# A change to a kernel

A Trainium2 kernel in Tile. Each change is traced through the code before it is run; then its result is given, and at the end why.

## The inputs

From the reference program:

~~~python
D_MODEL = 1024
BATCH = 1
SEQ = 1024
DEPTH = 1
D_MIX = D_MODEL
GROUP_WIDTH = D_MIX // 4
POOL_WINDOWS = (2, 4, 8, 16)
POOL_GROUP = GROUP_WIDTH // len(POOL_WINDOWS)
SCONV_K = 3
SSD_D_INNER = GROUP_WIDTH
SSD_HEAD_DIM = 64
SSD_HEADS = SSD_D_INNER // SSD_HEAD_DIM
SSD_GROUPS = 2
SSD_STATE = 128
SSD_CONV_K = 4
SSD_CHUNK = 128
SSD_CONV_DIM = SSD_D_INNER + 2 * SSD_GROUPS * SSD_STATE
S5_WIDTH = GROUP_WIDTH
S5_GROUP = 16
S5_GROUPS = S5_WIDTH // S5_GROUP
S5_STATE = 64
MLP_HIDDEN = 4 * D_MODEL
EPS = 1e-6
IN_SPLITS = (GROUP_WIDTH,
             GROUP_WIDTH, GROUP_WIDTH, GROUP_WIDTH,
             SSD_D_INNER, SSD_CONV_DIM, SSD_HEADS,
             S5_WIDTH)
D_IN_PROJ = sum(IN_SPLITS)
IN_SPLIT_IDX = tuple(int(v) for v in np.cumsum(IN_SPLITS)[:-1])
kernel_name = "hymba_style_pool_conv_ssd_s5_hybrid"
f32 = jnp.float32
_first_inputs = setup_inputs
_narrow_inputs = setup_inputs
~~~

The reference program's inputs, by name, type and shape:

~~~text
x: float32 [1, 1024, 1024]
c: float32 [1, 1024]
norm_mix_w: float32 [1, 1024]
norm_mlp_w: float32 [1, 1024]
ada_w: float32 [1, 1024, 6144]
ada_b: float32 [1, 6144]
w_in: float32 [1, 1024, 2308]
pool_w: float32 [1, 4, 64, 64]
pool_scale: float32 [1, 256]
sconv_w: float32 [1, 3, 256]
ssd_conv_w: float32 [1, 4, 768]
ssd_conv_b: float32 [1, 768]
ssd_dt_bias: float32 [1, 4]
ssd_a_log: float32 [1, 4]
ssd_d: float32 [1, 4]
s5_a_re: float32 [1, 16, 64]
s5_a_im: float32 [1, 16, 64]
s5_log_step: float32 [1, 16]
s5_b_re: float32 [1, 16, 64, 16]
s5_b_im: float32 [1, 16, 64, 16]
s5_c_re: float32 [1, 16, 16, 64]
s5_c_im: float32 [1, 16, 16, 64]
s5_d: float32 [1, 256]
s5_glu_w: float32 [1, 256, 256]
s5_glu_b: float32 [1, 256]
branch_norm_w: float32 [1, 1024]
w_out: float32 [1, 1024, 1024]
mlp_w1: float32 [1, 1024, 4096]
mlp_w2: float32 [1, 4096, 1024]
final_norm_w: float32 [1024]
~~~

## The kernel

This version passes the check below. Parts that the changes do not touch are left out, as marked.

~~~python
import math
from contextlib import ExitStack
import numpy as np
import concourse.bass as bass
import concourse.tile as tile
from concourse import mybir
from concourse._compat import with_exitstack
F32 = mybir.dt.float32
F32R = mybir.dt.float32r
BF16 = mybir.dt.bfloat16
I32 = mybir.dt.int32
AF = mybir.ActivationFunctionType
ALU = mybir.AluOpType
ADD, SUB, MUL = ALU.add, ALU.subtract, ALU.mult
D = 1024
S = 1024
NB = 8
P = 128
EPS = 1e-6
MAGIC = 12582912.0
LOG2E = 1.4426950408889634
LN2_HI = 0.693145751953125
LN2_LO = math.log(2.0) - LN2_HI
TWO_PI = 2.0 * math.pi
PI_1 = 6.28125
PI_2 = 0.001934051513671875
PI_3 = TWO_PI - PI_1 - PI_2
# ... lines 28 to 38 stand in the diff
for _k, _w in _PK:
    _OFF[_k] = (_n, _w)
# ... lines 41 to 47 stand in the diff
    const = ctx.enter_context(tc.tile_pool(name="const", bufs=1))
    sm = ctx.enter_context(tc.tile_pool(name="sm", bufs=1))
    gp = ctx.enter_context(tc.tile_pool(name="gp", bufs=1))
    wp = ctx.enter_context(tc.tile_pool(name="wp", bufs=1))
    pp = ctx.enter_context(tc.tile_pool(name="pp", bufs=4, space=bass.MemoryType.PSUM))
    dr = ctx.enter_context(tc.tile_pool(name="dr", bufs=1, space=bass.MemoryType.DRAM))
    def gran(name, dt=F32, tag="m"):
        return gp.tile([P, 1024], dt, tag=tag, name=name, bufs=BUFS[tag])
    def half(name, dt=F32, tag="s"):
        return gp.tile([P, 512], dt, tag=tag, name=name, bufs=BUFS[tag])
    def bank(name, tag="ms"):
        return pp.tile([P, 512], F32, tag=tag, name=name)
    def small(name, w):
        return sm.tile([P, w], F32, tag=name, name=name)
    def f(t):
        return t.bitcast(F32)
    def tap(name, ap):
        if dbg is not None and name in dbg:
            SY.dma_start(out=dbg[name], in_=ap)
    H = (slice(0, 512), slice(512, 1024))
    pkt = const.tile([P, NPK], F32, tag="pkt", name="pkt")
    def pv(name, lo=0, hi=None):
        o, w = _OFF[name]
# ... lines 71 to 77 stand in the diff
    xt = [gran(f"x{tb}", tag="x") for tb in range(NB)]
    def load_x(tbs):
        for tb in tbs:
            SY.dma_start(out=xt[tb], in_=x[tb * P:(tb + 1) * P, :])
    load_x(range(4))
    def load_w(src, name):
        t = wp.tile([P, 1024], F32, tag="ws", name=f"ws_{name}", bufs=2)
        SY.dma_start(out=t, in_=src)
        return t
    def split_w(t, name):
        hi = wp.tile([P, 1024], F32R, tag="wh", name=f"wh_{name}", bufs=4)
        lo = wp.tile([P, 1024], F32R, tag="wl", name=f"wl_{name}", bufs=4)
        with tc.high_priority():
# ... lines 91 to 151 stand in the diff
        assert arena["o"] <= arena["t"].shape[1]
        return arena["t"][:, o:o + w]
    def tt(a, b, op, o=None, eng=None):
        if o is None:
            o = tmp(a.shape[1])
        (eng or V).tensor_tensor(out=o, in0=a, in1=b, op=op)
        return o
    def tsc(a, s1, op0, s2=None, op1=None, o=None):
        if o is None:
            o = tmp(a.shape[1])
        if op1 is None:
            V.tensor_scalar(out=o, in0=a, scalar1=s1, scalar2=None, op0=op0)
# ... lines 164 to 166 left out
    def stt(a, s, b, op0, op1, o=None):
        if o is None:
            o = tmp(a.shape[1])
        V.scalar_tensor_tensor(out=o, in0=a, scalar=s, in1=b, op0=op0, op1=op1)
        return o
    def exp_parts(z):
        n = z.shape[1]
        zc = tsc(z, -87.0, ALU.max, 88.0, ALU.min)
        kf = tsc(zc, LOG2E, MUL, MAGIC, ADD)
        kf = tsc(kf, MAGIC, SUB, o=kf)
# ... lines 177 to 179 left out
        for q in (720.0, 120.0, 24.0, 6.0, 2.0, 1.0):
            stt(p, 1.0 / q, r, ADD, MUL, o=p)
        _cnt[0] += 1
        ki = sm.tile([P, n], I32, tag=f"ti{_cnt[0]}", name=f"ti{_cnt[0]}")
        V.tensor_scalar(out=ki, in0=kf, scalar1=127.0, scalar2=8388608.0, op0=ADD, op1=MUL)
        tk = ki.bitcast(F32)
        return tk, tt(p, tk, MUL)
    prm = {}
    def s5_small():
        R = prm
        new_arena("s5ar", 1024)
        o = _OFF["lst"][0]
        tk, pt = exp_parts(pkt[:, o:o + 12])
        ex = tt(tk, pt, ADD)
        step = ex[:, 0:8]
        R["aexp"] = small("aexp", 4)
        V.tensor_copy(out=R["aexp"], in_=ex[:, 8:12])
        are, aim = pv("are"), pv("aim")
        z = tt(are, step, MUL)
        tk, pt = exp_parts(z)
        mag = tt(tk, pt, ADD)
        mm1 = stt(tk, -1.0, pt, ADD, ADD)
        th = tt(aim, step, MUL)
        kf = tsc(th, 1.0 / TWO_PI, MUL, MAGIC, ADD)
        kf = tsc(kf, MAGIC, SUB, o=kf)
        r = stt(kf, -PI_1, th, MUL, ADD)
# ... lines 206 to 227 left out
        V.reciprocal(out=rden, in_=den)
# ... lines 229 to 236 left out
        V.tensor_copy(out=Lr[:, 8:16], in_=lre)
        V.tensor_copy(out=Li[:, 8:16], in_=lim)
# ... lines 239 to 257 left out
        for _ in range(3):
# ... lines 259 to 271 left out
        def powers(c1, s1, top, nm):
            c_, s_ = small(f"{nm}c", 8 * top), small(f"{nm}s", 8 * top)
            c3, s3 = (t.rearrange("p (q c) -> p q c", q=8) for t in (c_, s_))
            ta, tb = tmp(4 * top), tmp(4 * top)
            V.memset(c3[:, :, 0:1], 1.0)
            V.memset(s3[:, :, 0:1], 0.0)
            V.tensor_copy(out=c3[:, :, 1:2], in_=c1.unsqueeze(2))
            V.tensor_copy(out=s3[:, :, 1:2], in_=s1.unsqueeze(2))
            n = 2
            while n < top:
# ... lines 282 to 284 left out
                a3, b3 = (t[:, 0:8 * w].rearrange("p (q c) -> p q c", q=8) for t in (ta, tb))
                bc = lambda t: t[:, :, n:n + 1].to_broadcast([P, 8, w])
                x0, y0 = c3[:, :, 1:n], s3[:, :, 1:n]
                tt(x0, bc(c3), MUL, o=a3)
                tt(y0, bc(s3), MUL, o=b3)
                tt(a3, b3, SUB, o=c3[:, :, n + 1:2 * n])
                tt(x0, bc(s3), MUL, o=a3)
# ... lines 292 to 295 left out
        def square(c_, s_, co, so):
            stt(s_, 2.0, c_, MUL, MUL, o=so)
            stt(s_, -2.0, s_, MUL, MUL, o=co)
            tsc(co, 1.0, ADD, o=co)
            unit(co, so)
        R["elo"] = powers(c1, s1, 16, "elo")
        c16, s16 = tmp(8), tmp(8)
# ... lines 303 to 308 stand in the diff
    for b in range(2):
        G.dma_start(out=kpad[b][:, :, 0:112], in_=zt[0:32, 0:448].rearrange("p (q t) -> p q t", q=4))
    def s5_large(b):
        (Lr, Li), (fre, fim) = prm["L"], prm["f"]
        q0 = 4 * b
        ar, bd = half(f"s5ar{b}"), half(f"s5bd{b}")
        bbr, bbi, t1, t2, ncim = (ar[:, i * 64:(i + 1) * 64] for i in range(5))
        bdr, bdi = bd[:, 0:128], bd[:, 128:256]
        pq = lambda name: pv(name, q0 * 16, q0 * 16 + 64)
        r3 = lambda t: t.rearrange("p (q h) -> p q h", q=4)
        bq = lambda a: a[:, q0:q0 + 4].unsqueeze(2).to_broadcast([P, 4, 16])
        V.tensor_scalar(out=ncim, in0=pq("cim"), scalar1=-1.0, scalar2=None, op0=MUL)
        V.memset(bd[:, 0:256], 0.0)
        for o, x1, y1, x2, y2, op in ((bbr, fre, "bre", fim, "bim", SUB), (bbi, fre, "bim", fim, "bre", ADD)):
# ... lines 323 to 325 left out
        for o, src in ((bdr, bbr), (bdi, bbi)):
            o4 = o.rearrange("p (q g h) -> p q g h", q=4, g=2)
            for g2 in range(2):
                s_ = slice(64 * g2, 64 * g2 + 64)
                V.tensor_copy(out=o4[s_, :, g2, :], in_=r3(src)[s_])
        Lb = lambda t, lo: (t[:, lo * 8:lo * 8 + 64].rearrange("p (m q) -> p q m", m=8)[:, q0:q0 + 4, :]
                            .unsqueeze(3).to_broadcast([P, 4, 8, 16]))
        Bb = lambda a: r3(a).unsqueeze(2).to_broadcast([P, 4, 8, 16])
# ... lines 334 to 336 left out
        for nm, p1, p2, op in (("r", Lr, Li, SUB), ("i", Li, Lr, ADD)):
# ... lines 338 to 349 left out
        tt(Bb(ncim), Lb(Li, 1), MUL, o=g4(gb_))
        tt(ga, gb_, ADD, o=CPr)
        tt(Bb(ncim), Lb(Lr, 1), MUL, o=g4(ga))
        tt(Bb(pq("cre")), Lb(Li, 1), MUL, o=g4(gb_))
        tt(ga, gb_, SUB, o=CPi)
        kal = half(f"kal{b}")
        ps = bank(f"kps{b}")
# ... lines 357 to 364 left out
        A.copy(out=kal[0:32, :], in_=ps[0:32, :])
        k3 = kal.rearrange("p (q t) -> p q t", q=4)
        V.tensor_tensor(out=k3[0:32, :, 0:16], in0=k3[0:32, :, 0:16], in1=r3(pq("dmat"))[0:32], op=ADD)
        T = []
        SY.dma_start(out=kpad[b][:, :, 112:240], in_=k3[0:32])
        kp = kpad[b]
        for g2 in range(2):
            t = half(f"toep{g2}{b}", tag="t")
            src = bass.AP(tensor=kp.tensor, offset=kp[g2 * 16:g2 * 16 + 16].offset,
# ... lines 374 to 377 left out
        lo = [t[:, q0:q0 + 4, :].unsqueeze(2).to_broadcast([P, 4, 8, 16]) for t in prm["elo"]]
        hi = [t[:, q0:q0 + 4, :].unsqueeze(3).to_broadcast([P, 4, 8, 16]) for t in prm["ehi"]]
        tt(lo[0], hi[0], MUL, o=g4(ga))
        tt(lo[1], hi[1], MUL, o=g4(gb_))
        tt(ga, gb_, SUB, o=ct)
        tt(lo[0], hi[1], MUL, o=g4(ga))
        tt(lo[1], hi[0], MUL, o=g4(gb_))
        tt(ga, gb_, ADD, o=st)
        return WT, (CPr, CPi), T, (ct, st)
    def s5_half(b, tables, Vb, GT):
# ... lines 388 to 405 left out
        tt(pr, ct, MUL, o=t1)
        tt(pi, st, MUL, o=t2)
        tt(t1, t2, ADD, o=Zr)
        tt(pi, ct, MUL, o=t1)
        tt(pr, st, MUL, o=t2)
        tt(t1, t2, SUB, o=Zi)
# ... lines 412 to 418 left out
        for xx, a, c_, op in ((X[0], ct, st, SUB), (X[1], st, ct, ADD)):
# ... lines 420 to 422 left out
            last = V.tensor_tensor(out=q3(xx)[:, :, 1:128], in0=q3(t1)[:, :, 0:127], in1=q3(t2)[:, :, 0:127], op=op)
# ... lines 424 to 426 left out
        for g2 in range(2):
            ps = bank(f"s5y{b}{g2}")
            s_ = slice(64 * g2, 64 * g2 + 64)
# ... lines 430 to 443 left out
        for h in range(2):
            ps = bank(f"s5gp{b}{h}")
            for i4 in range(4):
                i = h * 4 + i4
                PE.transpose(ps[:, i4 * P:(i4 + 1) * P], Gs[:, i * P:(i + 1) * P], ident)
            A.copy(out=gt3[:, h * 4:(h + 1) * 4, :], in_=ps.rearrange("p (i c) -> p i c", i=4))
        return last
    def s5_glu(GT):
        ys = []
        hb = small("hglub", 2)
        glw = half("glw")
        SY.dma_start(out=glw, in_=w_gl)
        A.mul(out=hb, in_=pv("glub"), mul=0.5)
        for h in range(2):
            for mb in range(2):
                ps = bank(f"glu{mb}{h}")
                for k in range(2):
                    PE.matmul(ps, glw[:, k * 256 + mb * P:k * 256 + (mb + 1) * P], GT[k][:, H[h]],
                              start=(k == 0), stop=(k == 1))
                th = half(f"ydt{mb}{h}")
                A.activation(out=th, in_=ps, func=AF.Tanh, scale=0.25, bias=hb[:, mb:mb + 1])
                ys.append(th)
        for h in range(2):
            for mb in range(2):
                g = GT[mb][:, H[h]]
                V.scalar_tensor_tensor(out=g, in0=ys[2 * h + mb], scalar=1.0, in1=g, op0=ADD, op1=MUL)
        return [[t[:, H[h]] for h in range(2)] for t in GT]
    def proj_mm(ps, hi, lo, ub, lb, ks, halves, first, last):
        for w_, u_, a, b in ((hi, ub, True, False), (hi, lb, False, False), (lo, ub, False, True)):
            for h in halves:
                PE.matmul(ps[h], w_[:, ks], u_[:, H[h]], start=(a and first), stop=(b and last))
    between = [(s_, j) for s_ in (4, 3, 5) for j in range(NB)]
    def ada_some(n):
        for s_, j in between[:n]:
            ada_block(s_, j, load_w(adaT[s_ * 8 + j], f"ada{s_}_{j}"))
        del between[:n]
    def proj(m, nm):
        hi, lo = split_w(load_w(w_in[m], nm), nm)
        ps = [bank(f"pj{nm}{h}", "pj") for h in range(2)]
# ... lines 483 to 517 stand in the diff
            V.tensor_tensor(out=t, in0=f(uh[k]), in1=f(ul[k]), op=ADD)
            SY.dma_start(out=dbg["uT"][k], in_=t)
    cvwh, cvbh = small("cvwh", 24), small("cvbh", 6)
# ... lines 521 to 541 stand in the diff
    dts = small("dts", 32)
    dtd = dr.tile([S, 4], F32, tag="dtd", name="dtd")
    uh8 = [t.rearrange("p (c j) -> p j c", j=8) for t in uh]
    ul8 = [t.rearrange("p (c j) -> p j c", j=8) for t in ul]
    for j in range(8):
        ps = bank(f"s5p{j}", "pj")
        o = ps[:, 0:NS]
        for k in range(NB):
            wh, wl = (t[:, (k % 3) * NS:(k % 3 + 1) * NS] for t in s5w[k // 3])
            PE.matmul(o, uh8[k][:, j], wh, start=(k == 0), stop=False)
            PE.matmul(o, uh8[k][:, j], wl, start=False, stop=False)
            PE.matmul(o, ul8[k][:, j], wh, start=False, stop=(k == NB - 1))
        m = 7 - j
        for b in range(2):
            v4 = Vt[b].rearrange("p (g m h) -> p g m h", g=8, m=8)
            A.copy(out=v4[:, :, m, :], in_=ps[:, b * P:(b + 1) * P].rearrange("p (g h) -> p g h", g=8))
        A.copy(out=dts[:, j * 4:(j + 1) * 4], in_=ps[:, 256:260])
    G.dma_start(out=dtd.rearrange("(c j) h -> c (j h)", j=8), in_=dts)
    dtr = small("dtr", 32)
    G.dma_start(out=dtr.rearrange("p (q h) -> p q h", q=8), in_=dtd.rearrange("(q l) h -> l q h", q=8))
    GT = Vt
    tables = s5_large(0)
    arena["o"] = 0
    r8 = lambda t: t.rearrange("p (q h) -> p q h", q=8)
    hb8 = lambda t: t.unsqueeze(1).to_broadcast([P, 8, 4])
    dtx = tmp(32)
    tt(r8(dtr), hb8(pv("dtb")), ADD, o=r8(dtx))
    nab = stt(dtx, -1.0, dtx, MUL, ALU.min)
    tk, pt = exp_parts(nab)
    ex = tt(tk, pt, ADD)
    sden = tsc(ex, 2.0, ADD)
    V.reciprocal(out=sden, in_=sden)
    sv = tt(ex, sden, MUL)
# ... lines 575 to 580 left out
    dt = stt(p_, 2.0, rl, MUL, ADD, small("dt", 32))
    adt = tmp(32)
    V.scalar_tensor_tensor(out=r8(adt), in0=r8(dt), scalar=-1.0, in1=hb8(prm["aexp"]), op0=MUL, op1=MUL)
    ah = sm.tile([P, 32], F32R, tag="adth", name="adth")
    al = sm.tile([P, 32], F32R, tag="adtl", name="adtl")
    V.tensor_copy(out=ah, in_=adt)
    V.tensor_tensor(out=al, in0=adt, in1=f(ah), op=SUB)
# ... lines 588 to 590 left out
    ngb = const.tile([P, P], BF16, tag="ngb", name="ngb")
    A.activation(out=mgr, in_=pv("mle"), func=AF.Copy, scale=-1.0, bias=1.0)
    A.copy(out=oner, in_=one)
    onr = oner.to_broadcast([P, P])
    A.activation(out=mgb, in_=pv("mle"), func=AF.Copy, scale=-1.0, bias=1.0)
    A.activation(out=ngb, in_=ident, func=AF.Copy, scale=NEG)
    last = s5_half(0, tables, Vt[0], GT[0])
# ... lines 598 to 606 stand in the diff
    for t2_ in range(4):
        ps = bank(f"zp{t2_}", "pj")
        for e in range(2):
            o = ps[:, e * 256:(e + 1) * 256]
            ts_ = slice((2 * t2_ + e) * P, (2 * t2_ + e + 1) * P)
            for k in range(NB):
                wh, wl = (t[:, (k % 4) * 256:(k % 4 + 1) * 256] for t in zw[k // 4])
                PE.matmul(o, uh[k][:, ts_], wh, start=(k == 0), stop=False)
                PE.matmul(o, uh[k][:, ts_], wl, start=False, stop=False)
                PE.matmul(o, ul[k][:, ts_], wh, start=False, stop=(k == NB - 1))
        t = sz[t2_ // 2][:, H[t2_ % 2]]
        A.activation(out=t, in_=ps, func=AF.Tanh, scale=0.5)
        V.scalar_tensor_tensor(out=t, in0=t, scalar=1.0, in1=ps, op0=ADD, op1=MUL)
    def row_of(s_, nm):
        col = small(f"{nm}c", 8)
        tt(mod[:, s_ * 8:s_ * 8 + 8], pv("ada_b", s_ * 8, s_ * 8 + 8), ADD, o=col)
        row = gran(nm, tag="g5")
        for h in range(2):
            ps = bank(f"{nm}{h}")
            for j in range(4):
                PE.matmul(ps[:, j * P:(j + 1) * P], col[:, h * 4 + j:h * 4 + j + 1].to_broadcast([P, P]), ident,
                          start=True, stop=True)
            A.copy(out=row[:, H[h]], in_=ps)
        return row
    g1row = row_of(2, "g1row")
    ps = bank("sfx")
    for o, l_ in ((ps[:, 0:32], mgr), (ps[:, 32:64], onr)):
        PE.matmul(o, l_, ah, start=True, stop=False)
        PE.matmul(o, l_, al, start=False, stop=True)
    sfx = small("sfxe", 64)
    A.activation(out=sfx, in_=ps[:, 0:64], func=AF.Exp)
    cdec = sfx[:, 32:64]
    dtdte = tt(dt, sfx[:, 0:32], MUL, small("dtdte", 32))
    yc = xsT
    carry = small("carry", 256)
    h4 = lambda t: t.rearrange("p (g h l) -> p g h l", g=2, h=2)
    h64 = lambda t: t.rearrange("p (h e) -> p h e", h=4)
    for q in range(8):
        cs = slice(q * P, (q + 1) * P)
        qh = slice(q * 4, (q + 1) * 4)
        b64 = lambda t: t[:, qh].unsqueeze(2).to_broadcast([P, 4, 64])
        mb = pv("mle").unsqueeze(1).to_broadcast([P, 4, P])
# ... lines 649 to 656 stand in the diff
        PE.matmul(psd, mgr, R_[1], start=False, stop=False)
        PE.matmul(psd, ngb, mgb.unsqueeze(1).to_broadcast([P, 4, P]), start=False, stop=True)
        dec, E = half(f"dec{q}"), half(f"E{q}")
        A.activation(out=dec, in_=psd, func=AF.Exp)
        for g in range(2):
            PE.matmul(pss[:, g * P:(g + 1) * P], BT[g][:, cs], CT[g][:, cs], start=True, stop=True)
            PE.transpose(pst[:, g * P:(g + 1) * P], xsT[g][:, cs], ident)
            PE.transpose(pst[:, 256 + g * P:256 + (g + 1) * P], BT[g][:, cs], ident)
        tt(h4(dec), pss[:, 0:256].rearrange("p (g l) -> p g l", g=2).unsqueeze(2).to_broadcast([P, 2, 2, P]), MUL,
           o=h4(dec))
        xx, btk = half(f"xx{q}"), half(f"btk{q}")
# ... lines 668 to 671 left out
        tt(h64(pst[:, 0:256]), pv("ssdr").unsqueeze(2).to_broadcast([P, 4, 64]), MUL, o=h64(yv))
        if q < 7:
            A.copy(out=btk, in_=pst[:, 256:512])
        if q > 0:
# ... lines 676 to 678 left out
            for g in range(2):
                e2 = E[:, g * 256:(g + 1) * 256].rearrange("p (h l) -> p h l", h=2)
                tt(e2, CT[g][:, cs].unsqueeze(1).to_broadcast([P, 2, P]), MUL, o=e2)
        psy = bank(f"sy{q}")
        for hd in range(4):
# ... lines 684 to 687 left out
        if q < 7:
# ... lines 689 to 691 left out
            if q == 0:
                A.copy(out=carry, in_=pss[:, 256:512])
# ... lines 694 to 698 left out
        ss = stat(f"ssc{q}")
        A.activation(out=xdt, in_=yv, func=AF.Square, accum_out=ss)
        r = rstd_of(ss, 1.0 / 256, 4.0 * EPS, f"rsc{q}")
        V.tensor_scalar(out=yv, in0=yv, scalar1=r, scalar2=None, op0=MUL)
        for g in range(2):
            PE.transpose(psy[:, 256 + g * P:256 + (g + 1) * P], yv[:, g * P:(g + 1) * P], ident)
            A.copy(out=yc[g][:, cs], in_=psy[:, 256 + g * P:256 + (g + 1) * P])
    def norm_of(grp, y, eps, tag):
        ps = bank(f"bss{grp}", "pj")
        sq = [gran(f"sq{grp}{b}", tag=tag) for b in range(2)]
        for h in range(2):
            for b in range(2):
                A.activation(out=sq[b][:, H[h]], in_=y[b][h], func=AF.Square)
            tt(sq[0][:, H[h]], sq[1][:, H[h]], ADD, o=sq[0][:, H[h]])
        for tb in range(NB):
            PE.matmul(ps[:, tb:tb + 1], sq[0][:, tb * P:(tb + 1) * P], one, start=True, stop=True)
        r = small(f"br{grp}", 8)
        V.tensor_scalar(out=r, in0=ps[:, 0:8], scalar1=1.0 / 256, scalar2=eps, op0=MUL, op1=ADD)
# ... lines 717 to 727 stand in the diff
        def slide(o, i_, n, lo, hi):
            A.copy(out=o[lo:hi, 0:n], in_=i_[lo:hi, 0:n])
            tt(i_[lo:hi, n:], i_[lo:hi, :S - n], ADD, o=o[lo:hi, n:])
        if b == 0:
            slide(w_, v, 1, 0, 64)
            slide(t, v, 1, 64, 128)
            slide(w_, t, 2, 64, 128)
        else:
# ... lines 736 to 739 left out
            A.copy(out=w_[0:64, :], in_=t[0:64, :])
        tt(w_[:, 0:16], pv("corr", b * 16, b * 16 + 16), MUL, o=w_[:, 0:16])
        V.scalar_tensor_tensor(out=w_, in0=w_, scalar=pv("winv", b, b + 1), in1=v, op0=MUL, op1=SUB)
        return w_
    def pool_mix(b, w_):
        y = [half(f"ya{b}{h}", tag="t") for h in range(2)]
        for h in range(2):
            ps = bank(f"pm{b}{h}", "pj")
            PE.matmul(ps, plw[:, b * P:(b + 1) * P], w_[:, H[h]], start=True, stop=True)
            A.activation(out=y[h], in_=ps, func=AF.Copy, scale=pv("psc", b, b + 1))
        ya.append(y)
    yb = []
    def gated(b):
        qv, cv = gran(f"gq{b}"), gran(f"gv{b}")
        for h in range(2):
            A.copy(out=qv[:, H[h]], in_=gc[b][h])
        ps = proj(6 + b, f"gh{b}")
        for h in range(2):
            tt(qv[:, H[h]], ps[h], MUL, o=qv[:, H[h]])
        A.activation(out=cv, in_=qv, func=AF.Copy, scale=pv("scw", b * 3 + 2, b * 3 + 3))
        for j in range(2):
            d_ = 2 - j
            V.scalar_tensor_tensor(out=cv[:, d_:], in0=qv[:, :S - d_], scalar=pv("scw", b * 3 + j, b * 3 + j + 1),
                                   in1=cv[:, d_:], op0=MUL, op1=ADD)
        return cv
    pw0 = pool_window(0)
# ... lines 766 to 779 stand in the diff
        y = [half(f"yb{b}{h}", tag="t") for h in range(2)]
        for h in range(2):
            tt(cvs[b][:, H[h]], ps[h], MUL, o=y[h])
        yb.append(y)
    if stop <= 3:
        for n_, t_ in (("ya", ya), ("yb", yb), ("yc", yc), ("yd", yd)):
            for i in range(2):
                for h in range(2):
                    if dbg is not None:
                        SY.dma_start(out=dbg[f"{n_}{i}"][:, H[h]], in_=t_[i][:, H[h]] if n_ == "yc" else t_[i][h])
        return
    def prepare(grp, y, last=False):
        yh, yl = [], []
        for b in range(2):
            if last:
                hi, lo = ([half(f"y{n_}{grp}{b}{h}", F32R, t_) for h in range(2)] for n_, t_ in ("hs", "lt"))
            else:
                hi, lo = (gran(f"y{n_}{grp}{b}", F32R, "u") for n_ in "hl")
                hi, lo = ([t[:, H[h]] for h in range(2)] for t in (hi, lo))
            for h in range(2):
                A.copy(out=hi[h], in_=y[b][h])
                V.tensor_tensor(out=lo[h], in0=y[b][h], in1=f(hi[h]), op=SUB)
            yh.append(hi)
            yl.append(lo)
# ... lines 804 to 811 left out
    def project(prep, r, after_tb=None):
        grp, yh, yl, wo = prep
        for tb in range(NB):
            ts_ = slice((tb % 4) * P, (tb % 4 + 1) * P)
            for h in range(2):
# ... lines 817 to 825 left out
                else:
                    V.scalar_tensor_tensor(out=hh, in0=ps, scalar=r[:, tb:tb + 1], in1=hh, op0=MUL, op1=ADD)
            if after_tb is not None:
                after_tb(tb)
    pd, rd = prepare(3, yd), norm_of(3, yd, 16.0 * EPS, "u")
    ht = []
    for tb in range(NB):
        t = gran(f"h{tb}", tag="u")
        SY.dma_start(out=t, in_=x[tb * P:(tb + 1) * P, :])
        ht.append(t)
    pa, ra = prepare(0, ya), norm_of(0, ya, EPS, "m")
# ... lines 837 to 839 left out
    project(pa, ra, lambda tb: rb.append(norm_of(1, yb, EPS, "m")) if tb == 3 else None)
    pc = prepare(2, [[t[:, H[h]] for h in range(2)] for t in yc], True)
    project(pb, rb[0])
    vh = [gran(f"vh{k}", F32R, "u") for k in range(NB)]
    vl = [gran(f"vl{k}", F32R, "x") for k in range(NB)]
    nv = [None] * NB
    for j in range(NB):
        modulation(3, 4, j, amul2, ash2, "nw2")
    def to_v(tb):
        nv[tb] = gran(f"nv{tb}", tag="g5" if tb % 4 < 2 else "m")
        r = normalise(ht[tb], nv[tb], f"v{tb}")
        V.tensor_scalar(out=nv[tb], in0=ht[tb], scalar1=r, scalar2=None, op0=MUL)
        if tb % 4 == 3:
            for k in range(NB):
                modulated_T(nv, k, tb // 4, amul2, ash2, vh[k], vl[k], "v", k % 2)
    project(pc, None, to_v)
    if stop <= 4:
# ... lines 857 to 867 stand in the diff
            for k in range(NB):
                proj_mm(ps, hi, lo, vh[k], vl[k], slice(k * P, (k + 1) * P), (h,), k == 0, k == NB - 1)
            r = gran(f"r{m}{h}")[:, 0:512]
            A.activation(out=r, in_=ps[h], func=AF.Relu)
            tt(r, r, MUL, o=r)
            a, b = half(f"sh{m}{h}", F32R, "s"), half(f"sl{m}{h}", F32R, "t")
            A.copy(out=a, in_=r)
            V.tensor_tensor(out=b, in0=r, in1=f(a), op=SUB)
            shi.append(a)
            slo.append(b)
        return shi, slo
    def down(nb, acts):
        ws = []
        for i in range(KB):
            m = nb * KB + i
            t = load_w(w2[m], f"w2{m}")
            tt(t, g2row, MUL, o=t)
            ws.append(split_w(t, f"w2{m}"))
        for tb in range(NB):
            ts_ = slice((tb % 4) * P, (tb % 4 + 1) * P)
            for h in range(2):
                ps = bank(f"m2{nb}{tb}{h}")
                for i in range(KB):
                    (shi, slo), (whi, wlo) = acts[i], ws[i]
                    shi, slo = shi[tb // 4][:, ts_], slo[tb // 4][:, ts_]
                    PE.matmul(ps, shi, whi[:, H[h]], start=(i == 0), stop=False)
                    PE.matmul(ps, shi, wlo[:, H[h]], start=False, stop=False)
                    PE.matmul(ps, slo, whi[:, H[h]], start=False, stop=(i == KB - 1))
                tt(ht[tb][:, H[h]], ps, ADD, o=ht[tb][:, H[h]])
            if nb == NH - 1:
                finish(tb)
    fin = {}
    def finish(tb):
        if not fin:
            fin["w"] = gran("fw", tag="x")
            SY.dma_start(out=fin["w"], in_=fnw.broadcast_to([P, D]))
        o = gran(f"o{tb}")
        r = normalise(ht[tb], o, f"f{tb}")
        V.scalar_tensor_tensor(out=o, in0=ht[tb], scalar=r, in1=fin["w"], op0=MUL, op1=MUL)
        SY.dma_start(out=out[tb * P:(tb + 1) * P, :], in_=o)
# ... lines 908 to 913 stand in the diff
    down(*pend)
def pack(i):
    g = {k: np.asarray(v) for k, v in i.items()}
    z = np.float32
    col = lambda a: np.ascontiguousarray(a.reshape(-1, P).T)
    t = {}
    r = np.arange(P)
    t["ident"] = np.eye(P, dtype=z)
    t["mle"] = (r[:, None] <= r[None, :]).astype(z)
    win = np.repeat(np.array([2, 4, 8, 16], z), 64)
    t["winv"] = col((1.0 / win).astype(z))
    cnt = np.minimum(np.arange(1, 17, dtype=z)[None, :], win[:, None])
    t["corr"] = (win[:, None] / cnt).astype(z).reshape(2, P, 16).transpose(1, 0, 2).reshape(P, 32)
    t["nw"], t["nw2"], t["ada_b"] = col(g["norm_mix_w"][0]), col(g["norm_mlp_w"][0]), col(g["ada_b"][0])
    t["scw"] = g["sconv_w"][0].T.reshape(2, P, 3).transpose(1, 0, 2).reshape(P, 6)
    t["cvw"] = g["ssd_conv_w"][0].T.reshape(6, P, 4).transpose(1, 0, 2).reshape(P, 24)
    t["cvb"] = col(g["ssd_conv_b"][0])
    order = np.arange(256).reshape(2, 4, 2, 16).transpose(0, 2, 1, 3).reshape(256)
    rows = np.concatenate([np.arange(768), 768 + order])
    t["bw"] = col(g["branch_norm_w"][0][rows])
    t["psc"], t["glub"] = col(g["pool_scale"][0]), col(g["s5_glu_b"][0][order])
# ... lines 935 to 937 left out
    gq = lambda a: a.reshape(8, 2, 64, -1).transpose(1, 2, 0, 3).reshape(P, -1)
    t["are"], t["aim"] = gq(g["s5_a_re"][0]), gq(g["s5_a_im"][0])
    t["lst"] = gq(np.repeat(g["s5_log_step"][0][:, None], 64, 1))
    t["bre"], t["bim"] = gq(g["s5_b_re"][0]), gq(g["s5_b_im"][0])
    t["cre"], t["cim"] = gq(g["s5_c_re"][0].transpose(0, 2, 1)), gq(g["s5_c_im"][0].transpose(0, 2, 1))
    dm = np.zeros((P, 8, 16), z)
    d = g["s5_d"][0].reshape(8, 2, 16)
# ... lines 945 to 947 left out
    t["dmat"] = dm.reshape(P, 128)
    pw = np.zeros((P, 2, P), z)
    for b in range(2):
        for e in range(2):
            pw[e * 64:(e + 1) * 64, b, e * 64:(e + 1) * 64] = g["pool_w"][0][2 * b + e]
    wg = g["s5_glu_w"][0][order][:, order].reshape(2, P, 256).transpose(1, 0, 2).reshape(P, 512)
    wi = g["w_in"][0].reshape(8, P, -1).transpose(1, 0, 2)
    pk = np.concatenate([np.asarray(t[k], z).reshape(P, w) for k, w in _PK], axis=1)
    ada = np.ascontiguousarray(g["ada_w"][0].T).reshape(48, P, D)
    sd = np.concatenate([wi[:, :, 2052:2308], wi[:, :, 2048:2052]], axis=2)
    ws = np.zeros((3, P, 1024), z)
    for k in range(8):
        ws[k // 3, :, (k % 3) * 260:(k % 3 + 1) * 260] = sd[:, k]
    wz = wi[:, :, 1024:1280].reshape(P, 2, 1024).transpose(1, 0, 2)
# ... lines 962 to 968 stand in the diff
    import concourse.bacc as _bacc
    import concourse.tile as _tile
    from concourse import mybir as _mybir
    from concourse.bass_utils import run_bass_kernel_spmd as _run
    nc = _bacc.Bacc("TRN2", target_bir_lowering=False, num_devices=1)
    arrays, args = {}, []
    for name, a in pack(inputs).items():
        a = np.ascontiguousarray(a)
        arrays[f"in_{name}_dram"] = a
# ... lines 978 to 984 stand in the diff
~~~

## The check

Each version is built for the chip and then run in the instruction-level simulator with its race detector on. The run must end, and the outputs must be finite and agree with the reference within bounds. A version can fail by a data race, a semaphore race, a deadlock, NaN or inf, wrong values, a read of memory that it has not written, or a refusal by the build. The simulator fills memory that was never written with NaN and refuses most reads of bytes that still belong to an earlier tile. Tile gives a tile its slot at its first write; tiles of one tag take their slots in the order in which the code first writes them, while other ready work may be reordered; a deadlock over slots is found when the kernel is built.

## Change 1, to the kernel above

~~~diff
--- before.py
+++ after.py
@@ -28,11 +28,11 @@
 NEG = -1.0e30
 BUFS = {"u": 16, "x": 8, "m": 4, "g5": 3, "s": 8, "t": 8}
 _PK = [
-    ("ident", 128), ("mle", 128), ("winv", 2), ("corr", 32),
+    ("ident", 128), ("winv", 2), ("corr", 32),
     ("nw", 8), ("nw2", 8), ("ada_b", 48), ("bw", 8),
     ("scw", 6), ("cvw", 24), ("cvb", 6), ("psc", 2), ("glub", 2),
     ("dtb", 4), ("ssdr", 4), ("are", 8), ("aim", 8), ("lst", 8), ("alog", 4),
-    ("bre", 128), ("bim", 128), ("cre", 128), ("cim", 128), ("dmat", 128),
+    ("mle", 128), ("bre", 128), ("bim", 128), ("cre", 128), ("cim", 128), ("dmat", 128),
 ]
 _OFF = {}
 _n = 0
@@ -41,7 +41,7 @@
     _n += _w
 NPK = _n
 @with_exitstack
-def body(ctx: ExitStack, tc: tile.TileContext, x, c, pk, adaT, w_s5, w_z, w_pl, w_gl, w_in, w_out, w1, w2, fnw, out,
+def body(ctx: ExitStack, tc: tile.TileContext, x, c, pk, adaT, w_x, w_s5, w_z, w_pl, w_gl, w_in, w_out, w1, w2, fnw, out,
          dbg=None, stop=99):
     nc = tc.nc
     V, A, PE, G, SY = nc.vector, nc.scalar, nc.tensor, nc.gpsimd, nc.sync
@@ -71,7 +71,8 @@
         return pkt[:, o + lo:o + (w if hi is None else hi)]
     c_row = gran("c_row", tag="u")
     SY.dma_start(out=c_row[0:1, :], in_=c)
-    SY.dma_start(out=pkt, in_=pk)
+    first = _OFF["mle"][0]
+    SY.dma_start(out=pkt[:, 0:first], in_=pk[:, 0:first])
     ident = pv("ident")
     one = const.tile([P, 1], F32, tag="one", name="one")
     G.memset(one, 1.0)
@@ -91,61 +92,10 @@
             A.copy(out=hi, in_=t)
             V.tensor_tensor(out=lo, in0=t, in1=f(hi), op=SUB)
         return hi, lo
-    cond = gran("cond")
-    for h in range(2):
-        ps = bank(f"cb{h}", "pj")
-        PE.matmul(ps, one[0:1, :].to_broadcast([1, P]), c_row[0:1, H[h]], start=True, stop=True)
-        A.activation(out=cond[:, H[h]], in_=ps, func=AF.Tanh, scale=0.5)
-        V.scalar_tensor_tensor(out=cond[:, H[h]], in0=cond[:, H[h]], scalar=1.0, in1=ps, op0=ADD, op1=MUL)
-    mod = small("mod", 48)
-    def ada_load(s, j, tag="m"):
-        t = gran(f"ada{s}_{j}", tag=tag)
-        SY.dma_start(out=t, in_=adaT[s * 8 + j])
-        return t
-    def ada_block(s, j, t):
-        col = mod[:, s * 8 + j:s * 8 + j + 1]
-        V.scalar_tensor_tensor(out=t, in0=t, scalar=0.5, in1=cond, op0=MUL, op1=MUL, accum_out=col)
-    amul = small("amul", 8)
-    ash = small("ash", 8)
-    amul2 = small("amul2", 8)
-    ash2 = small("ash2", 8)
-    adab1 = small("adab1", 48)
-    V.tensor_scalar(out=adab1, in0=pv("ada_b"), scalar1=1.0, scalar2=None, op0=ADD)
-    def modulation(s_sh, s_sc, j, mulcol, shcol, wname):
-        i, k = s_sc * 8 + j, s_sh * 8 + j
-        V.scalar_tensor_tensor(out=mulcol[:, j:j + 1], in0=mod[:, i:i + 1], scalar=adab1[:, i:i + 1],
-                               in1=pv(wname, j, j + 1), op0=ADD, op1=MUL)
-        V.tensor_tensor(out=shcol[:, j:j + 1], in0=mod[:, k:k + 1], in1=pv("ada_b", k, k + 1), op=ADD)
-    mhalf = small("mhalf", 1)
-    V.memset(mhalf, -0.5)
-    def rstd_of(ss, scale, eps, name):
-        n = ss.shape[1]
-        r = stat(name, n)
-        G.tensor_scalar(out=r, in0=ss, scalar1=scale, scalar2=eps, op0=MUL, op1=ADD)
-        G.tensor_tensor(out=r, in0=r, in1=mhalf.to_broadcast([P, n]), op=ALU.pow)
-        return r
-    def stat(nm, w=1):
-        return sm.tile([P, w], F32, tag="stat", name=nm, bufs=8)
-    def normalise(t, junk, nm):
-        ss = stat(f"ss_{nm}")
-        A.activation(out=junk, in_=t, func=AF.Square, accum_out=ss)
-        return rstd_of(ss, 1.0 / D, EPS, f"rs_{nm}")
-    def modulated_T(n, k, h, mulcol, shcol, hi, lo, nm, act):
-        ps = bank(f"tp_{nm}{k}{h}")
-        for t4 in range(4):
-            PE.transpose(ps[:, t4 * P:(t4 + 1) * P], n[h * 4 + t4][:, k * P:(k + 1) * P], ident)
-        m, b = mulcol[:, k:k + 1], shcol[:, k:k + 1]
-        A.activation(out=hi[:, H[h]], in_=ps, func=AF.Identity, scale=m, bias=b)
-        t = half(f"t32_{nm}{k}{h}")
-        if act:
-            A.activation(out=t, in_=ps, func=AF.Identity, scale=m, bias=b)
-        else:
-            V.tensor_scalar(out=t, in0=ps, scalar1=m, scalar2=b, op0=MUL, op1=ADD)
-        V.tensor_tensor(out=lo[:, H[h]], in0=t, in1=f(hi[:, H[h]]), op=SUB)
     _cnt = [0]
     arena = {}
     def new_arena(name, w):
-        arena["t"], arena["o"] = gran(name, tag="g5") if w > 512 else half(name), 0
+        arena["t"], arena["o"] = gran(name, tag="u") if w > 512 else half(name), 0
     def tmp(w):
         o = arena["o"]
         arena["o"] = o + w
@@ -303,6 +253,59 @@
         square(R["elo"][0][:, :, 8], R["elo"][1][:, :, 8], c16, s16)
         R["ehi"] = powers(c16, s16, 8, "ehi")
         R.update(L=(Lr, Li), f=(fre, fim))
+    s5_small()
+    cond = gran("cond")
+    for h in range(2):
+        ps = bank(f"cb{h}", "pj")
+        PE.matmul(ps, one[0:1, :].to_broadcast([1, P]), c_row[0:1, H[h]], start=True, stop=True)
+        A.activation(out=cond[:, H[h]], in_=ps, func=AF.Tanh, scale=0.5)
+        V.scalar_tensor_tensor(out=cond[:, H[h]], in0=cond[:, H[h]], scalar=1.0, in1=ps, op0=ADD, op1=MUL)
+    mod = small("mod", 48)
+    lastload = [None]
+    def ada_load(s, j, tag="m"):
+        t = gran(f"ada{s}_{j}", tag=tag)
+        lastload[0] = SY.dma_start(out=t, in_=adaT[s * 8 + j])
+        return t
+    def ada_block(s, j, t):
+        col = mod[:, s * 8 + j:s * 8 + j + 1]
+        V.scalar_tensor_tensor(out=t, in0=t, scalar=0.5, in1=cond, op0=MUL, op1=MUL, accum_out=col)
+    amul = small("amul", 8)
+    ash = small("ash", 8)
+    amul2 = small("amul2", 8)
+    ash2 = small("ash2", 8)
+    adab1 = small("adab1", 48)
+    V.tensor_scalar(out=adab1, in0=pv("ada_b"), scalar1=1.0, scalar2=None, op0=ADD)
+    def modulation(s_sh, s_sc, j, mulcol, shcol, wname):
+        i, k = s_sc * 8 + j, s_sh * 8 + j
+        V.scalar_tensor_tensor(out=mulcol[:, j:j + 1], in0=mod[:, i:i + 1], scalar=adab1[:, i:i + 1],
+                               in1=pv(wname, j, j + 1), op0=ADD, op1=MUL)
+        V.tensor_tensor(out=shcol[:, j:j + 1], in0=mod[:, k:k + 1], in1=pv("ada_b", k, k + 1), op=ADD)
+    mhalf = small("mhalf", 1)
+    V.memset(mhalf, -0.5)
+    def rstd_of(ss, scale, eps, name):
+        n = ss.shape[1]
+        r = stat(name, n)
+        G.tensor_scalar(out=r, in0=ss, scalar1=scale, scalar2=eps, op0=MUL, op1=ADD)
+        G.tensor_tensor(out=r, in0=r, in1=mhalf.to_broadcast([P, n]), op=ALU.pow)
+        return r
+    def stat(nm, w=1):
+        return sm.tile([P, w], F32, tag="stat", name=nm, bufs=8)
+    def normalise(t, junk, nm):
+        ss = stat(f"ss_{nm}")
+        A.activation(out=junk, in_=t, func=AF.Square, accum_out=ss)
+        return rstd_of(ss, 1.0 / D, EPS, f"rs_{nm}")
+    def modulated_T(n, k, h, mulcol, shcol, hi, lo, nm, act):
+        ps = bank(f"tp_{nm}{k}{h}")
+        for t4 in range(4):
+            PE.transpose(ps[:, t4 * P:(t4 + 1) * P], n[h * 4 + t4][:, k * P:(k + 1) * P], ident)
+        m, b = mulcol[:, k:k + 1], shcol[:, k:k + 1]
+        A.activation(out=hi[:, H[h]], in_=ps, func=AF.Identity, scale=m, bias=b)
+        t = half(f"t32_{nm}{k}{h}")
+        if act:
+            A.activation(out=t, in_=ps, func=AF.Identity, scale=m, bias=b)
+        else:
+            V.tensor_scalar(out=t, in0=ps, scalar1=m, scalar2=b, op0=MUL, op1=ADD)
+        V.tensor_tensor(out=lo[:, H[h]], in0=t, in1=f(hi[:, H[h]]), op=SUB)
     kpad = [dr.tile([32, 4, 240], F32, tag=f"kpad{b}", name=f"kpad{b}") for b in range(2)]
     zt = half("zt")
     G.memset(zt, 0.0)
@@ -483,35 +486,76 @@
         for k in range(NB):
             proj_mm(ps, hi, lo, uh[k], ul[k], slice(k * P, (k + 1) * P), (0, 1), k == 0, k == NB - 1)
         return ps
-    NF = 3
-    ada_tag = ("g5", "m")
+    NX = 6
+    XAT = 8
     def ready(tbs):
         for tb in tbs:
-            r = normalise(xt[tb], gran(f"j_u{tb}", tag="u"), f"u{tb}")
+            r = normalise(xt[tb], gran(f"j_u{tb}", tag="u" if tb < 4 else "g5"), f"u{tb}")
             V.tensor_scalar(out=xt[tb], in0=xt[tb], scalar1=r, scalar2=None, op0=MUL)
-    ada = {(0, e): ada_load(e, 0, ada_tag[e]) for e in (1, 0)}
-    first = [load_w(w_in[10], "x0")]
-    load_x(range(4, NB))
+    xw = []
+    def load_xw(k):
+        t = wp.tile([P, 1024], F32, tag="ws", name=f"ws_x{k}", bufs=2)
+        SY.dma_start(out=t[:, 0:768], in_=w_x[k])
+        return t
+    def split_xw(k, t):
+        if k % 2 == 0:
+            xw.append([(wp.tile([P, 1024], F32R, tag=f"w{n_}", name=f"w{n_}_x{k}", bufs=4), half(f"w{n_}_y{k}", F32R, "t"))
+                       for n_ in "hl"])
+        (h4, h2), (l4, l2) = xw[-1]
+        e = k % 2
+        for hi, lo, a, w in ((h4, l4, 0, 512), (h2, l2, 512, 256)):
+            hi, lo, src = hi[:, e * w:(e + 1) * w], lo[:, e * w:(e + 1) * w], t[:, a:a + w]
+            A.copy(out=hi, in_=src)
+            V.tensor_tensor(out=lo, in0=src, in1=f(hi), op=SUB)
+    def xw_of(k, i):
+        (h4, h2), (l4, l2) = xw[k // 2]
+        o = (k % 2) * (512 if i < 4 else 256) + (i % 4) * P
+        return (h4, l4, o) if i < 4 else (h2, l2, o)
+    ada_tag = ("m", "g5")
+    uh = [gran(f"uh{k}", F32R, "u") for k in range(NB)] if False else []
+    ul = []
     ready(range(4))
-    uh, ul = [], []
-    fps = [[bank(f"pjx{i}{h}", "pj" if i < 2 else "ms") for h in range(2)] for i in range(NF)]
-    for k in range(NB):
-        for e in (1, 0):
-            ada_block(e, k, ada[k, e] if k == 0 else ada_load(e, k, ada_tag[e]))
-        modulation(0, 1, k, amul, ash, "nw")
-        uh.append(gran(f"uh{k}", F32R, "u"))
-        ul.append(gran(f"ul{k}", F32R, "u"))
-        for h in range(2):
-            if k == 0:
-                if h == 0:
-                    first[0] = split_w(first[0], "x0")
-                else:
-                    ready(range(4, NB))
+    xb = []
+    for h in range(2):
+        if h == 0:
+            ps = [bank(f"pjx{i}{h}", "pj" if i < 4 else "ms") for i in range(NX)]
+        for k in range(NB):
+            if h == 0:
+                t = load_xw(k)
+                ab = [ada_load(e, k, ada_tag[e]) for e in (1, 0)]
+                if k == XAT:
+                    with tc.issue_after(lastload[0].ins):
+                        load_x(range(4, NB))
+                split_xw(k, t)
+                for e in (1, 0):
+                    ada_block(e, k, ab[1 - e])
+                modulation(0, 1, k, amul, ash, "nw")
+                uh.append(gran(f"uh{k}", F32R, "u"))
+                ul.append(gran(f"ul{k}", F32R, "u"))
+            elif k == 0:
+                with tc.issue_after(lastload[0].ins):
+                    if XAT >= NB:
+                        load_x(range(4, NB))
+                    SY.dma_start(out=pkt[:, first:], in_=pk[:, first:])
+                    plw = small("plw", 256)
+                    SY.dma_start(out=plw, in_=w_pl)
+                ready(range(4, NB))
             modulated_T(xt, k, h, amul, ash, uh[k], ul[k], "u", True)
-        if k == 0:
-            first += [split_w(load_w(w_in[10 + i], f"x{i}"), f"x{i}") for i in range(1, NF)]
-        for i in range(NF):
-            proj_mm(fps[i], *first[i], uh[k], ul[k], slice(k * P, (k + 1) * P), (0, 1), k == 0, k == NB - 1)
+            if h == 1 and k == 0:
+                for i in range(NX):
+                    xb.append(gran(f"xb{i}", tag="x" if i < 4 else "m"))
+                    A.copy(out=xb[i][:, H[0]], in_=ps[i])
+                ps = [bank(f"pjx{i}{h}", "pj" if i < 4 else "ms") for i in range(NX)]
+            if h == 1:
+                ada_block(2, k, ada_load(2, k, "g5"))
+            for i in range(NX):
+                wh, wl, o = xw_of(k, i)
+                c_ = slice(o, o + P)
+                PE.matmul(ps[i], wh[:, c_], uh[k][:, H[h]], start=(k == 0), stop=False)
+                PE.matmul(ps[i], wh[:, c_], ul[k][:, H[h]], start=False, stop=False)
+                PE.matmul(ps[i], wl[:, c_], uh[k][:, H[h]], start=False, stop=(k == NB - 1))
+    for i in range(NX):
+        A.copy(out=xb[i][:, H[1]], in_=ps[i])
     if dbg is not None and "uT" in dbg:
         for k in range(8):
             t = gran(f"dbgu{k}")
@@ -521,21 +565,19 @@
     V.tensor_scalar(out=cvwh, in0=pv("cvw"), scalar1=0.5, scalar2=None, op0=MUL)
     V.tensor_scalar(out=cvbh, in0=pv("cvb"), scalar1=0.5, scalar2=None, op0=MUL)
     def conv_silu(i):
-        ps = fps[i] if i < NF else proj(10 + i, f"x{i}")
-        xb, cv, th = gran(f"xb{i}"), gran(f"cv{i}"), gran(f"xa{i}", tag="x")
-        for h in range(2):
-            A.copy(out=xb[:, H[h]], in_=ps[h])
-            A.activation(out=cv[:, H[h]], in_=ps[h], func=AF.Identity, scale=cvwh[:, i * 4 + 3:i * 4 + 4],
-                         bias=cvbh[:, i:i + 1])
+        cv, x_ = gran(f"cv{i}"), xb[i]
+        o = x_ if i < 4 else gran(f"xa{i}", tag="x")
+        A.activation(out=cv, in_=x_, func=AF.Identity, scale=cvwh[:, i * 4 + 3:i * 4 + 4], bias=cvbh[:, i:i + 1])
         for j in range(3):
             d_ = 3 - j
-            V.scalar_tensor_tensor(out=cv[:, d_:], in0=xb[:, :S - d_], scalar=cvwh[:, i * 4 + j:i * 4 + j + 1],
+            V.scalar_tensor_tensor(out=cv[:, d_:], in0=x_[:, :S - d_], scalar=cvwh[:, i * 4 + j:i * 4 + j + 1],
                                    in1=cv[:, d_:], op0=MUL, op1=ADD)
-        A.activation(out=th, in_=cv, func=AF.Tanh)
-        V.scalar_tensor_tensor(out=th, in0=th, scalar=1.0, in1=cv, op0=ADD, op1=MUL)
-        return th
-    xact = [conv_silu(i) for i in range(NF)]
-    s5_small()
+        A.activation(out=o, in_=cv, func=AF.Tanh)
+        V.scalar_tensor_tensor(out=o, in0=o, scalar=1.0, in1=cv, op0=ADD, op1=MUL)
+        return o
+    xact = [None] * NX
+    for i in (4, 5):
+        xact[i] = conv_silu(i)
     NS = 260
     s5w = [split_w(load_w(w_s5[i], f"s5{i}"), f"s5{i}") for i in range(3)]
     Vt = [gran(f"s5v{i}", tag="g5") for i in range(2)]
@@ -598,9 +640,8 @@
     with tc.issue_after(last.ins):
         s5_half(1, s5_large(1), Vt[1], GT[1])
     yd = s5_glu(GT)
-    for j in range(NB):
-        ada_block(2, j, ada_load(2, j, "x"))
-    xact += [conv_silu(i) for i in range(NF, 6)]
+    for i in range(4):
+        xact[i] = conv_silu(i)
     xsT, BT, CT = xact[0:2], xact[2:4], xact[4:6]
     zw = [split_w(load_w(w_z[i], f"z{i}"), f"z{i}") for i in range(2)]
     sz = [gran(f"sz{i}", tag="x") for i in range(2)]
@@ -649,8 +690,9 @@
         R_ = []
         for src, nm in ((ah, "Rh"), (al, "Rl")):
             o = half(f"{nm}{q}", F32R)
-            V.tensor_tensor(out=o.rearrange("p (h l) -> p h l", h=4), in0=mb,
-                            in1=f(src)[:, qh].unsqueeze(2).to_broadcast([P, 4, P]), op=MUL)
+            for hd in range(4):
+                A.activation(out=o[:, hd * P:(hd + 1) * P], in_=pv("mle"), func=AF.Copy,
+                             scale=f(src)[:, q * 4 + hd:q * 4 + hd + 1])
             R_.append(o)
         psd, pse, pss, pst = (bank(f"sd{n_}{q}") for n_ in "dest")
         PE.matmul(psd, mgr, R_[0], start=True, stop=False)
@@ -717,11 +759,8 @@
         G.tensor_tensor(out=r, in0=r, in1=mhalf.to_broadcast([P, 8]), op=ALU.pow)
         return r
     ya = []
-    plw = small("plw", 256)
-    SY.dma_start(out=plw, in_=w_pl)
     def pool_window(b):
         ps = proj(b, f"pl{b}")
-        ada_some(2)
         v, w_, t = gran(f"pv{b}"), gran(f"pw{b}"), gran(f"pt{b}")
         for h in range(2):
             A.copy(out=v[:, H[h]], in_=ps[h])
@@ -766,14 +805,11 @@
     pw1 = pool_window(1)
     pool_mix(0, pw0)
     gc = [proj(4, "gc0")]
-    ada_some(2)
     pool_mix(1, pw1)
     cvs = [gated(0)]
-    ada_some(2)
     gc.append(proj(5, "gc1"))
-    ada_some(2)
     cvs.append(gated(1))
-    ada_some(2)
+    ada_some(4)
     for b in range(2):
         ps = proj(2 + b, f"gb{b}")
         ada_some(2)
@@ -857,11 +893,11 @@
         for tb in range(NB):
             SY.dma_start(out=out[tb * P:(tb + 1) * P, :], in_=ht[tb])
         return
-    g2row = row_of(5, "g2row")
     KB = 2
     NH = 32 // KB
     def hidden(m):
         hi, lo = split_w(load_w(w1[m], f"w1{m}"), f"w1{m}")
+        ada_some(4)
         ps = [bank(f"m1{m}{h}", "pj") for h in range(2)]
         shi, slo = [], []
         for h in range(2):
@@ -908,6 +944,8 @@
     pend = None
     for nb in range(NH):
         acts = [hidden(nb * KB + i) for i in range(KB)]
+        if nb == 0:
+            g2row = row_of(5, "g2row")
         if pend is not None:
             down(*pend)
         pend = (nb, acts)
@@ -962,7 +1000,7 @@
     blk = lambda a: np.ascontiguousarray(a.reshape(8, P, -1, P).transpose(2, 1, 0, 3)).reshape(-1, P, 1024)
     return {
         "x": g["x"].reshape(S, D), "c": g["c"].reshape(1, D), "pk": np.ascontiguousarray(pk), "ada": ada,
-        "w_s5": ws, "w_z": wz, "w_pl": pw.reshape(P, 256), "w_gl": wg, "w_in": blk(g["w_in"][0][:, :2048]), "w_out": g["w_out"][0][rows].reshape(8, P, D),
+        "w_x": g["w_in"][0][:, 1280:2048].reshape(8, P, 768), "w_s5": ws, "w_z": wz, "w_pl": pw.reshape(P, 256), "w_gl": wg, "w_in": blk(g["w_in"][0][:, :1024]), "w_out": g["w_out"][0][rows].reshape(8, P, D),
         "w1": blk(g["mlp_w1"][0]), "w2": g["mlp_w2"][0].reshape(32, P, 1024), "fnw": g["final_norm_w"].reshape(1, D),
     }
 def kernel(**inputs):
@@ -978,7 +1016,7 @@
         args.append(nc.dram_tensor(f"in_{name}_dram", a.shape, _mybir.dt.from_np(a.dtype), kind="ExternalInput").ap())
     o = nc.dram_tensor("out_0_dram", (S, D), F32, kind="ExternalOutput").ap()
     args.append(o)
-    with _tile.TileContext(nc, schedule_with_timeline_sim=True) as tc:
+    with _tile.TileContext(nc) as tc:
         body(tc, *args)
     r = _run(nc, [arrays], core_ids=[0])
     return r.results[0]["out_0_dram"].reshape(1, S, D)
~~~

### Trace

1. The diff, hunk by hunk.
- `_PK`: "mle" moves behind "alog". The width is unchanged, and `lst` and `alog` stay adjacent.
- `body` gains `w_x`. The first `pkt` DMA covers only the columns before "mle".
- The cond/ada/modulation helpers move below `s5_small`. The arena tile moves from tag `g5` to tag `u`.
- `s5_small()` is called early. `ada_load` records `lastload`.
- The first projection becomes two passes over h with six banks, using `load_xw`, `split_xw` and `xb` (tags `x`, `m`, `t`, `wh`, `wl`, `ws`).
- `conv_silu` reads `xb`. Chunks 4 and 5 go first, and 0 to 3 go after `s5_glu`.
- The R tiles come from four ScalarE activations.
- `plw` loads earlier, the `ada_some` counts change, and `g2row` moves into the nb loop.
- `pack` gives `w_x` and a 1024-column `w_in`. The timeline option is dropped.

2. Late part of `pkt`. Does anything read "mle" or later columns before `SY.dma_start(out=pkt[:, first:], ...)`? The printed `s5_small` lines read `lst`, `alog`, `are` and `aim`, all before `first`, and `pkt[:, o:o + 12]` is lst 8 plus alog 4. `ident`, `ada_b` and `nw` are also in front. `bre`, `cre`, `dmat` and the mle uses come later in the code, so Tile orders them behind the second DMA. Closed for the printed lines.

3. PSUM. Pool `pp` has 4 banks per tag, `pj` and `ms`, eight in all. At h=0, `ps` takes pj 4 and ms 2, leaving two ms banks for the `tp_` tiles. At h=1, k=0 the six results are copied to `xb` before the new banks are first written. Each bank holds one group, started at k=0 and stopped at k=7. Evacuation needs no new bank, so this closes.

4. Tag `x`, 8 slots. xt0..7 fill it. The `xb0..3` tiles come at h=1, k=0. Pass h=1 transposes `n[h * 4 + t4]`, which is xt4..7, so the last reads of xt0..3 were at h=0, k=7. Their slots come free without help from `xb`. Then xa4 and xa5 follow xt4..7, and sz0 and sz1 bring the total to 4 + 2 + 2 = 8. It fits.

5. Tag `m`, 4 slots. `cond` is held for later ada blocks. In h=0 `ada1_k` is transient. From h=1, xb4 and xb5 make three, and `cv` makes four. conv_silu(4) frees its `cv` and xb4 before conv_silu(5) must finish. It fits.

6. Tags `t` and `wh`/`wl`. `split_xw` allocates at k = 0, 2, 4, 6: four `wh`, four `wl` and eight `t` halves, exactly 4, 4 and 8. At k=7, `e` is 1, and the slices 512:1024 and 256:512 stay inside the tiles. `load_xw` writes 768 columns, and the reads are 0:512 and 512:768. Closed.

7. Tag `u`, `"u": 16`. The first writes in code order are `c_row`, the arena `s5ar` (`gran(name, tag="u") if w > 512`, with w = 1024), `j_u0..3` (`tag="u" if tb < 4 else "g5"`), then uh0, ul0, ... uh7, ul7. Which are dead when uh/ul arrive? `c_row` ends with the cb matmuls and `j_u` ends with the Square pass. Is `s5ar` dead after `s5_small`?

8. Its later users: after `tables = s5_large(0)` the code has `arena["o"] = 0`, then `dtx = tmp(32)`, and `tmp` returns `arena["t"][:, o:o + w]`. The offset is reset with no `new_arena` printed, so `dtx`, `nab`, `sden` and `adt` are slices of the same `s5ar` tile. A tile is released only after all its accessors, so `s5ar` lives until `V.tensor_tensor(out=al, in0=adt, ...)`.

9. Run the slots. First trip, k=0: s5ar, uh0 and ul0 hold 3. Middle trip, k=3: 1 + 8 = 9. At k=7, uh7 makes 1 + 15 = 16. Then `ul7` needs a seventeenth slot. Can any uh or ul go first? All 16 are read by `PE.matmul(o, uh8[k][:, j], wh, ...)` and its ul8 twin, and again by the later `proj` calls. None is free.

10. Can `s5ar` be released without ul7? `dtx` reads `dtr`, which comes through `dtd` from `dts`, copied from `ps[:, 256:260]`. That group stops at k=7 with `ul8[k][:, j]`, a read of ul7. So ul7 waits for s5ar's release, that release waits for the dt chain, and the dt chain waits for ul7. Reordering ready work cannot break this, since no member is ready. In the version before, the arena sat in `g5` with Vt0 and Vt1: exactly three of three, with `u` free for sixteen. Left-out lines could hold another `new_arena`, but none is printed.

11. Remaining places. `g5`, 3 slots: j_u4..7, ada0 and ada2 tiles are transient, then Vt takes two. The R activation reads fp32 `mle` with a [P,1] `scale` from `f(src)`, legal on ScalarE by the Trainium skill's ScalarE page, which allows per-partition pointer scale. `w_in` blocks used are 0 to 7, matching 1024 columns. `ada_some` before the projections was 16 and is now 8. The rest of the 24 was issued in left-out lines before the old `g2row`, and `hidden` now adds 4 + 4 before `row_of(5)`, which fits that count.

12. Weighing: the one fault is the cycle over tag `u`, certain on every schedule as printed and met when the kernel is built, before any value exists. The forecast is a slot deadlock at `ul7`. The doubt is an unseen `new_arena`.

Verdict before the run: it deadlocks (chance of passing: 10 in 100).

### Result

The version deadlocked.

~~~text
DeadlockException: Deadlock detected!
Tile wh_s50_1049 (needed by I-1051, InstTensorCopy from kernel.py::92) is waiting for a slot of tag 'wh' of pool 'wp' (bufs=4); all of that tag's slots are held by wh_x0_374, wh_x2_464, wh_x4_554, wh_x6_644.
Tile ul7_700 (needed by I-709, InstTensorTensor from kernel.py::308) is waiting for a slot of tag 'u' of pool 'gp' (bufs=16); all of that tag's slots are held by s5ar_90, uh0_386, uh1_429, uh2_476, uh3_519, uh4_566, uh5_609, uh6_656, uh7_699, ul0_387, ul1_430, ul2_477, ul3_520, ul4_567, ul5_610, ul6_657.
Tile pjx01_784 (needed by I-793, InstMatmult from kernel.py::554) is waiting for a slot of tag 'pj' of pool 'pp' (bufs=4); all of that tag's slots are held by pjx00_362, pjx10_363, pjx20_364, pjx30_365.
Tile tp_u11_811 (needed by I-812, InstMatmult from kernel.py::300) is waiting for a slot of tag 'ms' of pool 'pp' (bufs=4); all of that tag's slots are held by pjx40_366, pjx41_788, pjx50_367, pjx51_789.
Tile ws_s52_1059 (needed by I-1060, InstDMACopy from kernel.py::86) is waiting for a slot of tag 'ws' of pool 'wp' (bufs=2); all of that tag's slots are held by ws_s50_1047, ws_s51_1053.
If the tiles on a line above must be live at the same time, raise bufs= for their tag or give some of them another tag.
  line 1019, in kernel: with _tile.TileContext(nc) as tc:
~~~

## Trying a fix

Step 10 found it: `s5ar_90` plus `uh0` to `uh7` and `ul0` to `ul6` fill all 16 slots of `u`, so `ul7_700` waits. The arena's late users need a tag outside `u`; `g5` holds it beside the two `Vt` tiles. The other waits follow.

~~~diff
--- before.py
+++ after.py
@@ -96,5 +96,5 @@
     arena = {}
     def new_arena(name, w):
-        arena["t"], arena["o"] = gran(name, tag="u") if w > 512 else half(name), 0
+        arena["t"], arena["o"] = gran(name, tag="g5") if w > 512 else half(name), 0
     def tmp(w):
         o = arena["o"]
~~~

Tag `u` then holds exactly sixteen `uh` and `ul` tiles. In `g5`, `s5ar` leaves two slots for `j_u4` to `j_u7` and the `ada1` and `ada2` tiles, all transient, and then `Vt0` and `Vt1` make three of three. The pj, ms and wh waits should clear with `ul7`. The remaining risk is tag `x`, with six slots held through the unprinted tiles of `s5_large` and `s5_half`, and the `ada_some` counts; a pass is likelier than not. Chance of passing: 77 in 100.

The patched version passed the check.

The run confirms that with the arena back in `g5` the build finds a slot for every tile and the values agree with the reference; the patched version was not run on a chip. The patch cures the fault for the check. It gives up the move of `s5ar` out of `g5`: the tile again holds one of three slots there until the dt chain ends. A fresh arena before the dt chain, taken from a tag other than `u`, is another place to mend, untested here.

## Why change 1 failed

The rule is that a tile's release depends on all its accessors, so resetting an offset inside it releases nothing. A slot wait becomes a circle when that last accessor needs the waiting tile and no other slot of the tag can come free. Before the change the arena shared `g5` with the two Vt tiles, three of three, and `u` was left to the 16 uh and ul tiles.

On a chip. The build stops while the instructions are being ordered, so no program exists and nothing reaches a chip.

The trace in hindsight. Steps 8 to 10 decided it: the reset without a new arena, the count of 16 held slots and the dt chain back to `ul7`.

Steps 5 and 11 swap two tags. Step 5 says "In h=0 `ada1_k` is transient" under `m`, and step 11 puts "ada0 and ada2 tiles" in `g5`. With `ada_tag = ("m", "g5")` indexed by e, `ada0_k` goes to `m` and `ada1_k` to `g5`. One transient tile remains in each, so neither fit changes.

Step 3 says the six results are copied to `xb` "before the new banks are first written". That is the order of the code, and it binds only `pj`: the holder list shows `pjx41` and `pjx51` with `ms` slots while `pjx40` and `pjx50` still held theirs. Evacuation still needs no new bank.

Step 11's remainder of the 24 `ada_some` blocks rests on left-out lines; the patched version passed with those counts. Step 12's doubt over an unseen `new_arena` is settled by the message: `s5ar_90` still holds its slot.

To carry over. When a scratch tile moves to another tag or is written earlier, follow it to its last slice, through any offset reset that reuses it, and count it against every tile of the new tag that its last user depends on.
